# A change to a kernel

A Trainium2 kernel in Tile for eight cores. Each change is traced through the code before it is run; then its result is given, and at the end why.

## The inputs

From the reference program:

~~~python
D_MODEL = 1024
BATCH = 1
SEQ = 1024
DEPTH = 1
CHUNK = 64
MIX_WIDTH = D_MODEL
POOL_WIDTH = MIX_WIDTH // 2
POOL_WINDOWS = (2, 4, 8, 16)
POOL_GROUPS = len(POOL_WINDOWS)
POOL_GROUP_DIM = POOL_WIDTH // POOL_GROUPS
HGRN_WIDTH = MIX_WIDTH - POOL_WIDTH
HGRN_EXPAND = 128
HGRN_HEADS = HGRN_WIDTH // HGRN_EXPAND
HGRN_DK = HGRN_EXPAND
HGRN_DV = HGRN_WIDTH // HGRN_HEADS
IN_COLS = POOL_WIDTH + 4 * HGRN_WIDTH
D_FF = 2816
CONV_WIDTH = 3
LN_EPS = 1e-5
RMS_EPS = 1e-6
ALPHA = (2.0 * DEPTH) ** 0.25
BETA = (8.0 * DEPTH) ** -0.25
kernel_name = "hymba_pool_hgrn2_deepnorm_block"
_first_inputs = setup_float32
_narrow_inputs = setup_float32
~~~

The reference program's inputs, by name, type and shape, before any split over the cores:

~~~text
x: bfloat16 [1, 1024, 1024]
w_in: bfloat16 [1, 1024, 2560]
pool_w: bfloat16 [1, 4, 128, 128]
pool_scale: bfloat16 [1, 512]
hgrn_lb: bfloat16 [2, 512]
hgrn_gnorm: bfloat16 [1, 128]
w_out: bfloat16 [1, 1024, 1024]
ln1_g: bfloat16 [1, 1024]
ln1_b: bfloat16 [1, 1024]
w_up: bfloat16 [1, 1024, 5632]
conv_w: bfloat16 [1, 3, 5632]
conv_b: bfloat16 [1, 5632]
w_down: bfloat16 [1, 2816, 1024]
ln2_g: bfloat16 [1, 1024]
ln2_b: bfloat16 [1, 1024]
~~~

## The kernel

This version passes the check below. Parts that the changes do not touch are left out, as marked.

~~~python
import numpy as np
import ml_dtypes
from concourse import mybir
import concourse.bass as bass
from concourse.kernels.custom_comms.mesh import tile_mesh_allgather_device, tile_mesh_alltoall_device
A = mybir.ActivationFunctionType
O = mybir.AluOpType
BF = mybir.dt.bfloat16
F32 = mybir.dt.float32
U16 = mybir.dt.uint16
ds = bass.ds
G8 = [list(range(8))]
ALPHA = 2.0 ** 0.25
WINDOWS = (2, 4, 8, 16)
NLEV = 5
# ... lines 16 to 18 left out
def _global_consts():
    t = np.arange(128)
    tau = t[:, None]
    tt = t[None, :]
    def span(lo, hi):
        return ((tau > lo) & (tau <= hi)).astype(np.float32)
    r8 = (tt // 8) * 8 + 3
    mats = [np.eye(128, dtype=np.float32), span(r8, tt) - span(tt, r8)]
    masks = [((tau // 8 == tt // 8) & (tau <= tt)).astype(np.float32)]
    for H in (8, 16, 32, 64):
        s0 = (tt // (2 * H)) * 2 * H
        r = s0 + H - 1
        mats.append(np.where(tt > r, span(r, tt), span(tt, r)))
        masks.append(((tau >= s0) & (tau <= r) & (tt > r)).astype(np.float32))
    mats.append((tau <= tt).astype(np.float32))
    mats.append((tau > tt).astype(np.float32))
    return np.concatenate(mats + masks, axis=1).astype(ml_dtypes.bfloat16)
NMAT = 8
def _core_consts():
    out = np.zeros((8, 128, 5 * 128), np.float32)
    t = np.arange(128)
    for c in range(8):
        h, j = c // 2, c % 2
        w = WINDOWS[h]
        tau, tt = t[:, None], t[None, :]
        band = ((tau <= tt) & (tau > tt - w)).astype(np.float32)
        diag = band / w - np.eye(128)
        first = band / np.minimum(tt + 1, w) - np.eye(128)
        cross = ((tau - 128) > tt - w).astype(np.float32) / w
        halo = np.zeros((128, 128), np.float32)
        halo[:16] = cross[112:]
        out[c, :, 0:128] = first if j == 0 else diag
        out[c, :, 128:256] = diag
        out[c, :, 256:384] = cross
        out[c, :, 384:512] = 0.0 if j == 0 else halo
        out[c, :, 512:640] = halo
    return out.astype(ml_dtypes.bfloat16)
def _flags():
    f = np.zeros((8, 128, 2), np.float32)
    for c in range(8):
        f[c, :, 0] = c % 2
    return f
def kernel(tc, ins, outs):
    nc = tc.nc
    V, S, G, T = nc.vector, nc.scalar, nc.gpsimd, nc.tensor
    D = nc.sync
    pid = nc.partition_id()
    h = nc.snap(pid // 2)
    j = nc.snap(pid % 2)
    x, w_in = ins["x"], ins["w_in"]
    gc_d = nc.inline_tensor(_global_consts(), name="gconst")
    cc_d = nc.inline_tensor(_core_consts(), name="cconst")
    fl_d = nc.inline_tensor(_flags(), name="fconst")
    from contextlib import ExitStack
    with ExitStack() as es:
        cp = es.enter_context(tc.sbuf_pool(name="cp", bufs=1))
        wp = es.enter_context(tc.sbuf_pool(name="wp", bufs=2))
        ps = es.enter_context(tc.psum_pool(name="ps", bufs=1))
        xin = [cp.tile([128, 2, 1024], BF, name=f"xin{w}") for w in range(2)]
        xh = [cp.tile([16, 1024], BF, name=f"xh{w}") for w in range(2)]
        gcst = cp.tile([128, (NMAT + NLEV) * 128], BF, name="gcst")
        w_f = cp.tile([128, 8, 128], BF, name="w_f")
        w_qg = cp.tile([128, 8, 256], BF, name="w_qg")
        w_ix = cp.tile([128, 8, 256], BF, name="w_ix")
        lbB = cp.tile([128, 2, 128], BF, name="lbB")
        prm = cp.tile([12, 128], BF, name="prm")
        flg = cp.tile([128, 2], F32, name="flg")
        ccst = cp.tile([128, 5 * 128], BF, name="ccst")
        pw = cp.tile([128, 128], BF, name="pw")
        cw = cp.tile([8, 352], BF, name="cw")
        w_out = cp.tile([128, 8, 512], BF, name="w_outt")
        xres = cp.tile([128, 2, 512], BF, name="xres")
        w_up = cp.tile([128, 2, 8, 352], BF, name="w_upt")
        rowB = cp.tile([128, 4, 512], BF, name="rowB")
        w_dn = cp.tile([128, 8, 3, 512], BF, name="w_dnt")
        wiv = w_in[0].rearrange("(k p) n -> p k n", p=128)
        def load_win(dst, base):
            D.dma_start(out=dst, in_=wiv[:, :, ds(h * 128 + base, 128)])
        def load_x(w):
            off = j * 240 if w == 0 else j * 256 + 496
# ... lines 99 to 119 stand in the diff
        for part in range(2):
            D.dma_start(out=cw[4 * part:4 * part + 3, :], in_=ins["conv_w"][0, :, ds(pid * 352 + 2816 * part, 352)])
            D.dma_start(out=cw[4 * part + 3:4 * part + 4, :], in_=ins["conv_b"][:, ds(pid * 352 + 2816 * part, 352)])
        bulk = []
        def bulk_load(out, in_, lag=2):
            i_ = D.dma_start(out=out, in_=in_)
            if len(bulk) >= lag:
                tc.add_manual_dep(i_.ins, bulk[-lag].ins.name, mybir.DependencyInfo(mybir.DependencyClass.Sync, mybir.DependencyReason.DATA), reason="pace bulk loads")
            bulk.append(i_)
        wov = ins["w_out"][0].rearrange("(k p) n -> p k n", p=128)
        for k in range(0, 8, 4):
            bulk_load(w_out[:, k:k + 4], wov[:, k:k + 4, ds(j * 512, 512)])
        for w in range(2):
# ... lines 133 to 141 stand in the diff
        for r in range(0, 8, 4):
            for m in range(3):
                n = 128 if m < 2 else 96
                bulk_load(w_dn[:n, r:r + 4, m, :], wdv[128 * m:128 * m + n, r:r + 4, ds(j * 512, 512)])
        def mat(k, n=1):
            return gcst[:, k * 128:(k + n) * 128]
        ident = mat(0)
        ones_t = cp.tile([128, 128], BF, name="ones_t")
        V.memset(ones_t[:], 1.0)
        ones_m = ones_t[:]
        def mask(l):
            return gcst[:, (NMAT + l) * 128:(NMAT + l + 1) * 128].bitcast(U16).unsqueeze(1).to_broadcast([128, 2, 128])
# ... lines 154 to 205 stand in the diff
                    T.matmul(pf[:, b], lhsT=xT[:, k, 16 + 128 * b:144 + 128 * b], rhs=w_f[:, k], start=k == 0, stop=k == 7)
            fc = wp.tile([128, 2, 128], F32, name="fc", bufs=1)
            V.tensor_scalar(out=fc[:], in0=pf[:], scalar1=-40.0, scalar2=None, op0=O.max)
            e1 = wp.tile([128, 2, 128], F32, name="e1", bufs=1)
            S.activation(out=e1[:], in_=fc[:], func=A.Exp, scale=-1.0)
            L1 = wp.tile([128, 2, 128], F32, name="L1", bufs=1)
            S.activation(out=L1[:], in_=e1[:], func=A.Ln, bias=1.0)
            le = wp.tile([128, 2, 128], F32, name="le", bufs=1)
            V.tensor_tensor(out=le[:], in0=e1[:], in1=bc2(lbRow), op=O.mult)
            L2 = le
            S.activation(out=L2[:], in_=le[:], func=A.Ln, bias=1.0)
            sn = wp.tile([128, 2, 128], F32, name="sn", bufs=1)
# ... lines 218 to 233 stand in the diff
            S.activation(out=LT[:], in_=eT[:], func=A.Ln, bias=1.0)
# ... lines 235 to 269 stand in the diff
            T.matmul(pn[:, 1], lhsT=mat(7), rhs=lh[:, 1], start=True, stop=True)
            pd1 = ps.tile([128, 2], F32, name="pd1", tag="s1", bufs=4)
            T.matmul(pd1[:, 0:1], lhsT=lh[:, 0], rhs=ones_t[:, 0:1], start=True, stop=False)
            T.matmul(pd1[:, 0:1], lhsT=lh[:, 1], rhs=ones_t[:, 0:1], start=False, stop=True)
            dn = wp.tile([128, 2, 128], F32, name="dn", bufs=1)
# ... lines 275 to 285 stand in the diff
            for b in range(2):
                T.matmul(pS[:], lhsT=kh[:, b], rhs=v[:, b], start=b == 0, stop=b == 1)
# ... lines 288 to 294 stand in the diff
                T.matmul(pe[:, b, :], lhsT=lh[:, b], rhs=mat(1), start=True, stop=True)
            S.activation(out=E[:, 0, 0:256], in_=pe[:].rearrange("p b t -> p (b t)"), func=A.Exp)
            S.activation(out=E[:, 0, 256:512], in_=pe[:].rearrange("p b t -> p (b t)"), func=A.Exp, scale=-1.0)
            for bank in range(1, 4):
                pe = ps.tile([128, 2, 2, 128], F32, name="pe", tag="s1", bufs=4)
                if bank < 3:
                    for b in range(2):
                        T.matmul(pe[:, :, b, :], lhsT=lh[:, b], rhs=mat(2 * bank, 2).rearrange("p (l t) -> p l t", l=2), start=True, stop=True)
                else:
                    for b in range(2):
                        T.matmul(pe[:, 0, b, :], lhsT=lh[:, b], rhs=mat(6), start=True, stop=True)
                    T.matmul(pe[:, 1, 0, :], lhsT=lh[:, 0], rhs=mat(7), start=True, stop=True)
                    T.matmul(pe[:, 1, 1, :], lhsT=lh[:, 1], rhs=mat(6), start=True, stop=False)
                    T.matmul(pe[:, 1, 1, :], lhsT=lh[:, 0], rhs=ones_m, start=False, stop=True)
                S.activation(out=E[:, bank], in_=pe[:].rearrange("p l b t -> p (l b t)"), func=A.Exp)
            x8q = wp.tile([128, 256], BF, name="x8q", bufs=1)
            V.tensor_tensor(out=x8q[:], in0=q2[:], in1=E[:, 0, 0:256], op=O.mult)
            x8k = wp.tile([128, 256], BF, name="x8k", bufs=1)
            V.tensor_tensor(out=x8k[:], in0=kT[:], in1=E[:, 0, 256:512], op=O.mult)
            lev = [(x8k, x8q)]
            for li, H in enumerate((8, 16, 32, 64)):
                X = wp.tile([128, 256], BF, name=f"X{H}", bufs=1)
                Ev = E[:, 1 + li // 2, 256 * (li % 2):256 * (li % 2) + 256].rearrange("p (n s i) -> p n s i", s=2, i=H)
                Xv = X[:].rearrange("p (n s i) -> p n s i", s=2, i=H)
                V.tensor_tensor(out=Xv[:, :, 0], in0=kT[:].rearrange("p (n s i) -> p n s i", s=2, i=H)[:, :, 0], in1=Ev[:, :, 0], op=O.mult)
                V.tensor_tensor(out=Xv[:, :, 1], in0=q2[:].rearrange("p (n s i) -> p n s i", s=2, i=H)[:, :, 1], in1=Ev[:, :, 1], op=O.mult)
                lev.append((X, X))
            qP = wp.tile([128, 256], BF, name="qP", bufs=1)
            V.tensor_tensor(out=qP[:], in0=q2[:], in1=E[:, 3, 0:256], op=O.mult)
            kS = wp.tile([128, 128], BF, name="kS", bufs=1)
# ... lines 325 to 333 stand in the diff
                for b in range(2):
                    T.matmul(pl[:, b], lhsT=a_[:, 128 * b:128 * b + 128], rhs=b_[:, 128 * b:128 * b + 128], start=True, stop=True)
                V.copy_predicated(out=P[:], mask=mask(l), data=pl[:])
            p2 = ps.tile([128, 128], F32, name="p2", tag="s1", bufs=4)
# ... lines 338 to 344 stand in the diff
            T.matmul(pd[:, 1], lhsT=xp[:, 1], rhs=ccst[:, 128:256], start=True, stop=False)
# ... lines 346 to 358 stand in the diff
            sin = wp.tile([128, 128], BF, name="sin")
# ... lines 360 to 369 stand in the diff
                t1 = wp.tile([128, 128], F32, name="t1s", bufs=1)
                V.scalar_tensor_tensor(out=t1[:], in0=ss[:], scalar=dd[:], in1=s0, op0=O.mult, op1=O.add)
                V.scalar_tensor_tensor(out=sin[:], in0=t1[:], scalar=flg[:, 0:1], in1=ss[:], op0=O.mult, op1=O.add)
            po = ps.tile([128, 256], F32, name="po", tag="s1", bufs=4)
            T.matmul(po[:, 0:128], lhsT=v[:, 0], rhs=P[:, 0], start=True, stop=False)
            T.matmul(po[:, 0:128], lhsT=sin[:], rhs=qP[:, 0:128], start=False, stop=True)
            T.matmul(po[:, 128:256], lhsT=v[:, 1], rhs=P[:, 1], start=True, stop=False)
            T.matmul(po[:, 128:256], lhsT=v[:, 0], rhs=P2[:], start=False, stop=False)
            T.matmul(po[:, 128:256], lhsT=sin[:], rhs=qt[:], start=False, stop=True)
            o2 = wp.tile([128, 256], BF, name="o2", bufs=1)
# ... lines 380 to 396 stand in the diff
            sv = wp.tile([128, 2], F32, name=f"sv{nm}")
            V.bn_aggr(out=sv[:], in_=bs[:])
            sr = wp.tile([128, 8, 2], F32, name=f"sr{nm}")
            tile_mesh_allgather_device(tc, sr[:], sv[:], "R p f -> S p R f", replica_groups=G8, stream="n")
            yield
            pr = wp.tile([128, 2, 2], F32, name=f"pr{nm}")
            V.tensor_copy(out=pr[:], in_=sr[:, ds(2 * h, 2), :])
            q = wp.tile([128, 8], F32, name=f"nq{nm}")
            V.tensor_tensor(out=q[:, 0:2], in0=pr[:, 0], in1=pr[:, 1], op=O.add)
            V.tensor_tensor(out=q[:, 2:3], in0=pr[:, 0, 0:1], in1=pr[:, 1, 0:1], op=O.subtract)
            V.tensor_tensor(out=q[:, 3:4], in0=q[:, 2:3], in1=q[:, 2:3], op=O.mult)
            V.scalar_tensor_tensor(out=q[:, 4:5], in0=q[:, 3:4], scalar=0.5, in1=q[:, 1:2], op0=O.mult, op1=O.add)
            V.tensor_scalar(out=q[:, 5:6], in0=q[:, 0:1], scalar1=0.5, scalar2=None, op0=O.mult)
            S.activation(out=q[:, 6:7], in_=q[:, 4:5], func=A.Ln, scale=0.5, bias=eps[:, 1:2])
            S.activation(out=q[:, 7:8], in_=q[:, 6:7], func=A.Exp, scale=-0.5)
            zn = wp.tile([128, 512], BF, name=f"zn{nm}")
            V.tensor_scalar(out=zn[:], in0=z[:], scalar1=q[:, 5:6], scalar2=q[:, 7:8], op0=O.subtract, op1=O.mult)
            res[0] = zn
        def stage2(w, res):
            yrv = res["y", w]
            px = ps.tile([128, 512], F32, name="px", tag="m", bufs=1)
            for a in range(2):
                for hh in range(4):
                    T.matmul(px[:], lhsT=yrv[:, a, 2 * hh:2 * hh + 2, :].rearrange("p r i -> p (r i)"), rhs=w_out[:, 4 * a + hh, :], start=a + hh == 0, stop=a * 4 + hh == 7)
            z = wp.tile([128, 512], F32, name="z", bufs=1)
            V.scalar_tensor_tensor(out=z[:], in0=xres[:, w, :], scalar=ALPHA, in1=px[:], op0=O.mult, op1=O.add)
            r_ = {}
            yield from norm(z, "1", r_)
            zn = r_[0]
            hs = wp.tile([128, 4, 128], BF, name="hs")
            pz = ps.tile([128, 4, 128], BF, name="pz", tag="m", bufs=1)
# ... lines 428 to 434 stand in the diff
            G.tensor_tensor(out=hr[:], in0=zn[:], in1=rowB[:, 0], op=O.mult)
            hr2 = wp.tile([128, 512], F32, name="hr2")
            G.tensor_tensor(out=hr2[:], in0=hr[:], in1=rowB[:, 1], op=O.add)
            res["h", w] = hT
            res["r", w] = hr2
            yield
        tails = {}
        def stage3(w, res):
            hT = res["h", w]
            asend = wp.tile([128, 8, 3, 128], BF, name="asend", bufs=1)
            if True:
                G.memset(asend[96:128, :, 2, :], 0.0)
            accs = {}
            for m in range(3):
                n = 128 if m < 2 else 96
                for part in range(2):
                    pu = ps.tile([128, 512], F32, name="pu", tag="u", bufs=3)
                    for kt in range(8):
                        c_, k = kt // 4, kt % 4
                        rhs = hT[:, :, k, :].rearrange("p (b c) (j i) -> p c j b i", c=2, j=2)[:, c_]
                        T.matmul(pu[:n, :], lhsT=w_up[:, part, kt, 128 * m:128 * m + n], rhs=rhs, start=kt == 0, stop=kt == 7)
                    u = wp.tile([128, 514], BF, name="u", bufs=3)
                    if w == 0:
                        G.memset(u[:n, 0:2], 0.0)
                    else:
                        G.tensor_copy(out=u[:n, 0:2], in_=tails[m, part][:n, :])
                    S.copy(out=u[:n, 2:514], in_=pu[:n, :])
                    if w == 0:
                        tl = cp.tile([128, 2], BF, name=f"tl{m}{part}")
                        G.tensor_copy(out=tl[:n, :], in_=u[:n, 512:514])
                        tails[m, part] = tl
                    m2 = wp.tile([128, 512], BF, name="m2")
                    S.activation(out=m2[:n, :], in_=pu[:n, :], func=A.Identity, scale=cvp(m, part, 2), bias=cvp(m, part, 3))
                    m0 = wp.tile([128, 512], BF, name="m0")
                    (G if part == 1 else V).tensor_scalar(out=m0[:n, :], in0=u[:n, 0:512], scalar1=cvp(m, part, 0), scalar2=None, op0=O.mult)
                    m1 = wp.tile([128, 512], BF, name="m1")
                    V.tensor_scalar(out=m1[:n, :], in0=u[:n, 1:513], scalar1=cvp(m, part, 1), scalar2=None, op0=O.mult)
                    s_ = wp.tile([128, 512], BF, name="s_")
                    V.tensor_tensor(out=s_[:n, :], in0=m2[:n, :], in1=m1[:n, :], op=O.add)
                    ac = wp.tile([128, 512], BF, name=f"ac{part}", bufs=3)
                    V.tensor_tensor(out=ac[:n, :], in0=s_[:n, :], in1=m0[:n, :], op=O.add)
                    accs[m, part] = ac
                    yield
            for m in range(3):
                n = 128 if m < 2 else 96
                ga = wp.tile([128, 512], BF, name="ga")
                S.activation(out=ga[:n, :], in_=accs[m, 0][:n, :], func=A.Gelu_apprx_tanh)
                for jj in range(2):
                    o_ = asend[:n, :, m, 64 * jj:64 * jj + 64].rearrange("p (b c) i -> p b c i", c=2)
                    def dp(t_):
                        return t_[:n, 256 * jj:256 * jj + 256].rearrange("p (b i) -> p b i", b=4).unsqueeze(2).to_broadcast([n, 4, 2, 64])
                    V.tensor_tensor(out=o_, in0=dp(ga), in1=dp(accs[m, 1]), op=O.mult)
                yield
            arv = wp.tile([128, 8, 3, 128], BF, name="arv")
            tile_mesh_alltoall_device(tc, arv[:].rearrange("p r m t -> p r (m t)"), asend[:].rearrange("p r m t -> p r (m t)"), replica_groups=G8, stream="a")
            res["a", w] = arv
            yield
        def stage4(w, res):
            arv, hr2 = res["a", w], res["r", w]
            pz2 = ps.tile([128, 512], F32, name="pz2", tag="m", bufs=1)
            for R in range(8):
                for m in range(3):
                    n = 128 if m < 2 else 96
                    T.matmul(pz2[:], lhsT=arv[:n, R, m, :], rhs=w_dn[:n, R, m, :], start=R + m == 0, stop=R == 7 and m == 2)
            z2 = wp.tile([128, 512], F32, name="z2", bufs=1)
            V.scalar_tensor_tensor(out=z2[:], in0=hr2[:], scalar=ALPHA, in1=pz2[:], op0=O.mult, op1=O.add)
            r_ = {}
            yield from norm(z2, "2", r_)
            zn2 = r_[0]
            o1 = wp.tile([128, 512], BF, name="o1", bufs=1)
            V.tensor_tensor(out=o1[:], in0=zn2[:], in1=rowB[:, 2], op=O.mult)
            ob = wp.tile([128, 512], BF, name="ob")
            V.tensor_tensor(out=ob[:], in0=o1[:], in1=rowB[:, 3], op=O.add)
            oall = wp.tile([128, 8, 512], BF, name="oall", tag="big8")
            tile_mesh_allgather_device(tc, oall[:], ob[:], "R p f -> S p R f", replica_groups=G8, stream="o")
            for jj in range(2):
                dst = outs[0][0, 512 * w + 256 * jj:512 * w + 256 * jj + 256, :].rearrange("(b i) (c n) -> i b c n", b=4, c=2)
                D.dma_start(out=dst, in_=oall[64 * jj:64 * jj + 64].rearrange("p (b c) n -> p b c n", c=2))
            yield
        res = {}
        gens = {}
        stages = {1: stage1, 2: stage2, 3: stage3, 4: stage4}
# ... lines 517 to 536 stand in the diff
            adv(2, 1, 9)
            adv(3, 0, 9)
# ... lines 539 to 543 stand in the diff
~~~

## The check

Each version is built for the chip and then run in the instruction-level simulator with its race detector on. The run must end, and the outputs must be finite and agree with the reference within bounds. A version can fail by a data race, a semaphore race, a deadlock, NaN or inf, wrong values, a read of memory that it has not written, or a refusal by the build. The simulator fills memory that was never written with NaN and refuses most reads of bytes that still belong to an earlier tile. Tile gives a tile its slot at its first write; tiles of one tag take their slots in the order in which the code first writes them, while other ready work may be reordered; a deadlock over slots is found when the kernel is built.

## Change 1, to the kernel above

~~~diff
--- before.py
+++ after.py
@@ -99,21 +99,21 @@
             for b in range(2):
                 D.dma_start(out=xin[w][:, b], in_=x[0, ds(j * 256 + 512 * w + 128 * b, 128), :])
             D.dma_start(out=xh[w][:], in_=x[0, ds(off, 16), :])
+        S.dma_start(out=lbB[:], in_=ins["hgrn_lb"][:, ds(h * 128, 128)].unsqueeze(0).to_broadcast([128, 2, 128]))
         S.dma_start(out=gcst[:, 0:128], in_=gc_d[:, 0:128])
-        S.dma_start(out=lbB[:], in_=ins["hgrn_lb"][:, ds(h * 128, 128)].unsqueeze(0).to_broadcast([128, 2, 128]))
-        S.dma_start(out=prm[0:2, :], in_=ins["hgrn_lb"][:, ds(h * 128, 128)])
-        S.dma_start(out=prm[2:3, :], in_=ins["hgrn_gnorm"][:, :])
-        S.dma_start(out=prm[3:4, :], in_=ins["pool_scale"][:, ds(h * 128, 128)])
-        S.dma_start(out=prm[4:8, :], in_=ins["ln1_g"][0, ds(j * 512, 512)].rearrange("(k p) -> k p", p=128))
-        S.dma_start(out=prm[8:12, :], in_=ins["ln1_b"][0, ds(j * 512, 512)].rearrange("(k p) -> k p", p=128))
-        S.dma_start(out=flg[:], in_=fl_d[ds(pid, 1), :, :].rearrange("o p f -> (o p) f"))
         load_x(0)
         load_win(w_f[:], 1024)
+        D.dma_start(out=prm[0:2, :], in_=ins["hgrn_lb"][:, ds(h * 128, 128)])
+        D.dma_start(out=prm[2:3, :], in_=ins["hgrn_gnorm"][:, :])
+        D.dma_start(out=prm[3:4, :], in_=ins["pool_scale"][:, ds(h * 128, 128)])
+        D.dma_start(out=prm[4:8, :], in_=ins["ln1_g"][0, ds(j * 512, 512)].rearrange("(k p) -> k p", p=128))
+        D.dma_start(out=prm[8:12, :], in_=ins["ln1_b"][0, ds(j * 512, 512)].rearrange("(k p) -> k p", p=128))
+        load_win(w_ix[:, :, 0:128], 1536)
+        D.dma_start(out=gcst[:, 128:], in_=gc_d[:, 128:])
         load_win(w_qg[:, :, 0:128], 512)
-        D.dma_start(out=gcst[:, 128:], in_=gc_d[:, 128:])
-        load_win(w_ix[:, :, 0:128], 1536)
         load_win(w_qg[:, :, 128:256], 2048)
         load_win(w_ix[:, :, 128:256], 0)
+        D.dma_start(out=flg[:], in_=fl_d[ds(pid, 1), :, :].rearrange("o p f -> (o p) f"))
         D.dma_start(out=ccst[:], in_=cc_d[ds(pid, 1), :, :].rearrange("o p f -> (o p) f"))
         D.dma_start(out=pw[:], in_=ins["pool_w"][0, ds(h, 1), :, :].rearrange("o p f -> (o p) f"))
         load_x(1)
@@ -133,9 +133,9 @@
             for jj in range(2):
                 bulk_load(xres[64 * jj:64 * jj + 64, w, :], x[0, ds(h * 64 + 512 * w + 256 * jj, 64), ds(j * 512, 512)])
         wuv = ins["w_up"][0].rearrange("(k p) n -> p k n", p=128)
-        for k in range(0, 8, 4):
+        for k in range(0, 8, 2):
             for part in range(2):
-                bulk_load(w_up[:, part, k:k + 4], wuv[:, k:k + 4, ds(pid * 352 + 2816 * part, 352)])
+                bulk_load(w_up[:, part, k:k + 2], wuv[:, k:k + 2, ds(pid * 352 + 2816 * part, 352)])
         for k, nm in enumerate(("ln1_g", "ln1_b", "ln2_g", "ln2_b")):
             bulk_load(rowB[:, k, :], ins[nm][:, ds(j * 512, 512)].to_broadcast([128, 512]))
         wdv = ins["w_down"][0].rearrange("(r f) n -> f r n", f=352)
@@ -154,52 +154,62 @@
         eps = cp.tile([128, 3], F32, name="eps")
         V.memset(eps[:, 0:1], 1e-6)
         V.memset(eps[:, 1:2], 1e-5)
+        warm = cp.tile([1, 8], F32, name="warm")
         S.preload_act_table_set("natural_log_exp_and_others")
-        pp = ps.tile([128, 64], BF, name="pp", tag="m", bufs=1)
-        T.transpose(pp[:, 0:12], prm[:, :], ident[0:12, 0:12])
-        for m in range(3):
-            n = 128 if m < 2 else 96
-            T.transpose(pp[0:n, 16 + 8 * m:24 + 8 * m], cw[:, 128 * m:128 * m + n], ident[0:8, 0:8])
+        S.activation(out=warm[:, 0:3], in_=eps[0:1, 0:3], func=A.Exp)
+        def dense(n):
+            pw_ = ps.tile([128, 512], F32, name="pwarm", tag="u", bufs=3)
+            for _ in range(n):
+                T.matmul(pw_[:, 0:128], lhsT=ones_m, rhs=ones_m, start=True, stop=True)
+        def bc2(ap):
+            return ap.unsqueeze(1).to_broadcast([128, 2, 128])
+        lr_ = cp.tile([128, 4, 128], F32, name="lrow")
+        lbr = cp.tile([128, 2, 128], F32, name="lbr")
+        lw_ = cp.tile([128, 3, 128], F32, name="lw_")
+        lbRow, omlRow = lbr[:, 0], lbr[:, 1]
         prmT = cp.tile([128, 40], F32, name="prmT")
-        V.memset(prmT[:], 0.0)
-        V.tensor_copy(out=prmT[:, 0:12], in_=pp[:, 0:12])
-        V.tensor_copy(out=prmT[:, 16:32], in_=pp[:, 16:32])
-        V.tensor_copy(out=prmT[0:96, 32:40], in_=pp[0:96, 32:40])
+        lq = cp.tile([128, 6], F32, name="lq")
+        l1mlb = lq[:, 4:5]
+        def lb_rows():
+            V.tensor_tensor(out=lr_[:, 0], in0=lbB[:, 1], in1=lbB[:, 0], op=O.subtract)
+            V.tensor_scalar(out=lr_[:, 1], in0=lr_[:, 0], scalar1=40.0, scalar2=None, op0=O.min)
+            V.tensor_scalar(out=lw_[:, 0], in0=lr_[:, 0], scalar1=-1.0, scalar2=40.0, op0=O.mult, op1=O.min)
+            S.activation(out=lr_[:, 2], in_=lr_[:, 1], func=A.Exp)
+            S.activation(out=lw_[:, 1], in_=lw_[:, 0], func=A.Exp)
+            S.activation(out=lr_[:, 3], in_=lr_[:, 2], func=A.Ln, bias=1.0)
+            S.activation(out=lw_[:, 2], in_=lw_[:, 1], func=A.Ln, bias=1.0)
+            S.activation(out=lbr[:, 0], in_=lr_[:, 3], func=A.Exp, scale=-1.0)
+            S.activation(out=lbr[:, 1], in_=lw_[:, 2], func=A.Exp, scale=-1.0)
+        def params():
+            pp = ps.tile([128, 16], BF, name="pp", tag="m", bufs=1)
+            T.transpose(pp[:, 0:12], prm[:, :], ident[0:12, 0:12])
+            V.tensor_copy(out=prmT[:, 0:12], in_=pp[:, 0:12])
+            V.tensor_tensor(out=lq[:, 0:1], in0=prmT[:, 0:1], in1=prmT[:, 1:2], op=O.subtract)
+            V.tensor_scalar(out=lq[:, 1:2], in0=lq[:, 0:1], scalar1=40.0, scalar2=None, op0=O.min)
+            S.activation(out=lq[:, 2:3], in_=lq[:, 1:2], func=A.Exp)
+            S.activation(out=lq[:, 3:4], in_=lq[:, 2:3], func=A.Ln, bias=1.0)
+            V.tensor_scalar(out=lq[:, 4:5], in0=lq[:, 3:4], scalar1=-1.0, scalar2=None, op0=O.mult)
+        cwT = cp.tile([128, 24], F32, name="cwT")
+        def conv_params():
+            pp = ps.tile([128, 24], BF, name="ppc", tag="m", bufs=1)
+            for m in range(3):
+                n = 128 if m < 2 else 96
+                T.transpose(pp[0:n, 8 * m:8 * m + 8], cw[:, 128 * m:128 * m + n], ident[0:8, 0:8])
+            V.tensor_copy(out=cwT[:, 0:16], in_=pp[:, 0:16])
+            V.tensor_copy(out=cwT[0:96, 16:24], in_=pp[0:96, 16:24])
         def cvp(m, part, k):
             n = 128 if m < 2 else 96
-            return prmT[0:n, 16 + 8 * m + 4 * part + k:16 + 8 * m + 4 * part + k + 1]
-        lq = cp.tile([128, 6], F32, name="lq")
-        V.tensor_tensor(out=lq[:, 0:1], in0=prmT[:, 0:1], in1=prmT[:, 1:2], op=O.subtract)
-        V.tensor_scalar(out=lq[:, 1:2], in0=lq[:, 0:1], scalar1=40.0, scalar2=None, op0=O.min)
-        S.activation(out=lq[:, 2:3], in_=lq[:, 1:2], func=A.Exp)
-        S.activation(out=lq[:, 3:4], in_=lq[:, 2:3], func=A.Ln, bias=1.0)
-        V.tensor_scalar(out=lq[:, 4:5], in0=lq[:, 3:4], scalar1=-1.0, scalar2=None, op0=O.mult)
-        l1mlb = lq[:, 4:5]
-        lr_ = cp.tile([128, 4, 128], F32, name="lrow")
-        lbr = cp.tile([128, 2, 128], F32, name="lbr")
-        V.tensor_tensor(out=lr_[:, 0], in0=lbB[:, 1], in1=lbB[:, 0], op=O.subtract)
-        V.tensor_scalar(out=lr_[:, 1], in0=lr_[:, 0], scalar1=40.0, scalar2=None, op0=O.min)
-        S.activation(out=lr_[:, 2], in_=lr_[:, 1], func=A.Exp)
-        S.activation(out=lr_[:, 3], in_=lr_[:, 2], func=A.Ln, bias=1.0)
-        S.activation(out=lbr[:, 0], in_=lr_[:, 3], func=A.Exp, scale=-1.0)
-        lw_ = cp.tile([128, 3, 128], F32, name="lw_")
-        V.tensor_scalar(out=lw_[:, 0], in0=lr_[:, 0], scalar1=-1.0, scalar2=40.0, op0=O.mult, op1=O.min)
-        S.activation(out=lw_[:, 1], in_=lw_[:, 0], func=A.Exp)
-        S.activation(out=lw_[:, 2], in_=lw_[:, 1], func=A.Ln, bias=1.0)
-        S.activation(out=lbr[:, 1], in_=lw_[:, 2], func=A.Exp, scale=-1.0)
-        lbRow, omlRow = lbr[:, 0], lbr[:, 1]
-        def bc2(ap):
-            return ap.unsqueeze(1).to_broadcast([128, 2, 128])
+            return cwT[0:n, 8 * m + 4 * part + k:8 * m + 4 * part + k + 1]
         st_state = {}
         def stage1(w, res):
             xT = wp.tile([128, 8, 272], BF, name="xT")
-            pts = []
             for b in range(2):
                 pt = ps.tile([128, 8, 128], BF, name="pt", tag="s1", bufs=4)
                 for k in range(8):
                     T.transpose(pt[:, k, :], xin[w][:, b, 128 * k:128 * k + 128], ident)
                 V.tensor_copy(out=xT[:, 0:4, 16 + 128 * b:144 + 128 * b], in_=pt[:, 0:4])
                 S.copy(out=xT[:, 4:8, 16 + 128 * b:144 + 128 * b], in_=pt[:, 4:8])
+            yield "xT"
             pf = ps.tile([128, 2, 128], F32, name="pf", tag="s1", bufs=4)
             for b in range(2):
                 for k in range(8):
@@ -218,16 +228,14 @@
             G.tensor_tensor(out=sn[:], in0=fc[:], in1=L1[:], op=O.add)
             lh = wp.tile([128, 2, 128], BF, name="lh", bufs=1)
             V.tensor_tensor(out=lh[:], in0=L2[:], in1=L1[:], op=O.subtract)
-            yield
+            yield "f"
             pfT = ps.tile([128, 256], F32, name="pfT", tag="s1", bufs=4)
             for k in range(8):
                 T.matmul(pfT[:], lhsT=w_f[:, k], rhs=xT[:, k, 16:272], start=k == 0, stop=k == 7)
+            if w == 0:
+                params()
             fcT = wp.tile([128, 256], F32, name="fcT", bufs=1)
             V.tensor_scalar(out=fcT[:], in0=pfT[:], scalar1=-40.0, scalar2=None, op0=O.max)
-            pqg = ps.tile([128, 2, 256], F32, name="pqg", tag="s1", bufs=4)
-            for z in range(2):
-                for k in range(8):
-                    T.matmul(pqg[:, z], lhsT=w_qg[:, k, 128 * z:128 * z + 128], rhs=xT[:, k, 16:272], start=k == 0, stop=k == 7)
             eT = wp.tile([128, 256], F32, name="eT", bufs=1)
             S.activation(out=eT[:], in_=fcT[:], func=A.Exp, scale=-1.0)
             LT = eT
@@ -235,35 +243,14 @@
             sT = wp.tile([128, 256], F32, name="sT", bufs=1)
             G.tensor_tensor(out=sT[:], in0=fcT[:], in1=LT[:], op=O.add)
             kT = wp.tile([128, 256], BF, name="kT", bufs=1)
+            pi = ps.tile([128, 256], F32, name="pi", tag="s1", bufs=4)
+            for b in range(2):
+                for k in range(8):
+                    T.matmul(pi[:, 128 * b:128 * b + 128], lhsT=xT[:, k, 16 + 128 * b:144 + 128 * b], rhs=w_ix[:, k, 0:128], start=k == 0, stop=k == 7)
+            v = wp.tile([128, 2, 128], BF, name="v", bufs=1)
+            S.copy(out=v[:].rearrange("p b t -> p (b t)"), in_=pi[:])
             S.activation(out=kT[:], in_=sT[:], func=A.Exp, scale=-1.0, bias=l1mlb)
-            qc = wp.tile([128, 512], F32, name="qc", bufs=1)
-            V.tensor_scalar(out=qc[:], in0=pqg[:].rearrange("p z t -> p (z t)"), scalar1=-40.0, scalar2=None, op0=O.max)
-            S.activation(out=qc[:], in_=qc[:], func=A.Exp, scale=-1.0)
-            S.activation(out=qc[:], in_=qc[:], func=A.Ln, bias=1.0)
-            S.activation(out=qc[:], in_=qc[:], func=A.Exp, scale=-1.0)
-            qs = qc[:].rearrange("p (z t) -> p z t", z=2)
-            q2 = wp.tile([128, 256], BF, name="q2", bufs=1)
-            V.tensor_tensor(out=q2[:], in0=pqg[:, 0], in1=qs[:, 0], op=O.mult)
-            gate = wp.tile([128, 256], BF, name="gate")
-            V.scalar_tensor_tensor(out=gate[:], in0=pqg[:, 1], scalar=prmT[:, 2:3], in1=qs[:, 1], op0=O.mult, op1=O.mult)
-            yield
-            pth = ps.tile([128, 8, 16], BF, name="pth", tag="s1", bufs=4)
-            for k in range(8):
-                T.transpose(pth[:, k, :], xh[w][:, 128 * k:128 * k + 128], ident[0:16, 0:16])
-            V.tensor_copy(out=xT[:, :, 0:16], in_=pth[:])
-            pix = ps.tile([128, 2, 256], F32, name="pix", tag="s1", bufs=4)
-            for z in range(2):
-                for b in range(2):
-                    for k in range(8):
-                        T.matmul(pix[:, z, 128 * b:128 * b + 128], lhsT=xT[:, k, 16 + 128 * b:144 + 128 * b], rhs=w_ix[:, k, 128 * z:128 * z + 128], start=k == 0, stop=k == 7)
-            vx = wp.tile([128, 4, 128], BF, name="vx", bufs=1)
-            V.tensor_copy(out=vx[:].rearrange("p a b -> p (a b)"), in_=pix[:].rearrange("p a b -> p (a b)"))
-            v, xp = vx[:, 0:2], vx[:, 2:4]
-            pxh = ps.tile([16, 128], F32, name="pxh", tag="s1", bufs=4)
-            for k in range(8):
-                T.matmul(pxh[:], lhsT=xT[:, k, 0:16], rhs=w_ix[:, k, 128:256], start=k == 0, stop=k == 7)
-            xph = wp.tile([16, 128], BF, name="xph")
-            V.tensor_copy(out=xph[:], in_=pxh[:])
+            yield "i"
             pn = ps.tile([128, 2, 128], F32, name="pn", tag="s1", bufs=4)
             T.matmul(pn[:, 0], lhsT=mat(7), rhs=lh[:, 0], start=True, stop=False)
             T.matmul(pn[:, 0], lhsT=ones_m, rhs=lh[:, 1], start=False, stop=True)
@@ -275,11 +262,14 @@
             V.tensor_tensor(out=dn[:], in0=pn[:], in1=sn[:], op=O.subtract)
             en = dn
             S.activation(out=en[:], in_=dn[:], func=A.Exp)
-            kh = wp.tile([128, 2, 128], BF, name="kh", bufs=1)
-            V.tensor_tensor(out=kh[:], in0=en[:], in1=bc2(omlRow), op=O.mult)
             snd = wp.tile([128, 130], BF, name="snd")
             dt_ = wp.tile([128, 1], F32, name="dt_")
             S.activation(out=dt_[:], in_=pd1[:, 0:1], func=A.Exp)
+            kh = wp.tile([128, 2, 128], BF, name="kh", bufs=1)
+            V.tensor_tensor(out=kh[:], in0=en[:], in1=bc2(omlRow), op=O.mult)
+            pq = ps.tile([128, 256], F32, name="pq", tag="s1", bufs=4)
+            for k in range(8):
+                T.matmul(pq[:], lhsT=w_qg[:, k, 0:128], rhs=xT[:, k, 16:272], start=k == 0, stop=k == 7)
             V.tensor_copy(out=snd[:, 128:129], in_=dt_[:])
             V.tensor_tensor(out=snd[:, 129:130], in0=dt_[:], in1=snd[:, 128:129], op=O.subtract)
             pS = ps.tile([128, 128], F32, name="pS", tag="s1", bufs=4)
@@ -288,7 +278,14 @@
             V.tensor_copy(out=snd[:, 0:128], in_=pS[:])
             srv = wp.tile([128, 8, 130], BF, name="srv")
             tile_mesh_allgather_device(tc, srv[:], snd[:], "R p f -> S p R f", replica_groups=G8, stream="st")
-            yield
+            qc = wp.tile([128, 256], F32, name="qc", bufs=1)
+            V.tensor_scalar(out=qc[:], in0=pq[:], scalar1=-40.0, scalar2=None, op0=O.max)
+            S.activation(out=qc[:], in_=qc[:], func=A.Exp, scale=-1.0)
+            S.activation(out=qc[:], in_=qc[:], func=A.Ln, bias=1.0)
+            S.activation(out=qc[:], in_=qc[:], func=A.Exp, scale=-1.0)
+            q2 = wp.tile([128, 256], BF, name="q2", bufs=1)
+            V.tensor_tensor(out=q2[:], in0=pq[:], in1=qc[:], op=O.mult)
+            yield "st"
             E = wp.tile([128, 4, 512], BF, name="E", bufs=1)
             pe = ps.tile([128, 2, 128], F32, name="pe", tag="s1", bufs=4)
             for b in range(2):
@@ -325,9 +322,10 @@
             V.tensor_tensor(out=kS[:], in0=kT[:, 0:128], in1=E[:, 3, 256:384], op=O.mult)
             qt = wp.tile([128, 128], BF, name="qt", bufs=1)
             V.tensor_tensor(out=qt[:], in0=q2[:, 128:256], in1=E[:, 3, 384:512], op=O.mult)
-            yield
+            yield "X"
             P = wp.tile([128, 2, 128], BF, name="P")
             G.memset(P[:], 0.0)
+            pls = []
             for l in range(NLEV):
                 pl = ps.tile([128, 2, 128], F32, name="pl", tag="s1", bufs=4)
                 a_, b_ = lev[l]
@@ -338,7 +336,34 @@
             T.matmul(p2[:], lhsT=kS[:], rhs=qP[:, 128:256], start=True, stop=True)
             P2 = wp.tile([128, 128], BF, name="P2", bufs=1)
             S.copy(out=P2[:], in_=p2[:])
-            yield
+            yield "sc"
+            pg = ps.tile([128, 256], F32, name="pg", tag="s1", bufs=4)
+            for k in range(8):
+                T.matmul(pg[:], lhsT=w_qg[:, k, 128:256], rhs=xT[:, k, 16:272], start=k == 0, stop=k == 7)
+            gc_ = wp.tile([128, 256], F32, name="gc_", bufs=1)
+            V.tensor_scalar(out=gc_[:], in0=pg[:], scalar1=-40.0, scalar2=None, op0=O.max)
+            S.activation(out=gc_[:], in_=gc_[:], func=A.Exp, scale=-1.0)
+            S.activation(out=gc_[:], in_=gc_[:], func=A.Ln, bias=1.0)
+            S.activation(out=gc_[:], in_=gc_[:], func=A.Exp, scale=-1.0)
+            gate = wp.tile([128, 256], BF, name="gate")
+            V.scalar_tensor_tensor(out=gate[:], in0=pg[:], scalar=prmT[:, 2:3], in1=gc_[:], op0=O.mult, op1=O.mult)
+            yield "g"
+            pth = ps.tile([128, 8, 16], BF, name="pth", tag="s1", bufs=4)
+            for k in range(8):
+                T.transpose(pth[:, k, :], xh[w][:, 128 * k:128 * k + 128], ident[0:16, 0:16])
+            V.tensor_copy(out=xT[:, :, 0:16], in_=pth[:])
+            pxp = ps.tile([128, 2, 128], F32, name="pxp", tag="s1", bufs=4)
+            for b in range(2):
+                for k in range(8):
+                    T.matmul(pxp[:, b], lhsT=xT[:, k, 16 + 128 * b:144 + 128 * b], rhs=w_ix[:, k, 128:256], start=k == 0, stop=k == 7)
+            pxh = ps.tile([16, 128], F32, name="pxh", tag="s1", bufs=4)
+            for k in range(8):
+                T.matmul(pxh[:], lhsT=xT[:, k, 0:16], rhs=w_ix[:, k, 128:256], start=k == 0, stop=k == 7)
+            xp = wp.tile([128, 2, 128], BF, name="xp", bufs=1)
+            S.copy(out=xp[:], in_=pxp[:])
+            xph = wp.tile([16, 128], BF, name="xph")
+            S.copy(out=xph[:], in_=pxh[:])
+            yield "xp"
             pd = ps.tile([128, 2, 128], F32, name="pd", tag="s1", bufs=4)
             T.matmul(pd[:, 0], lhsT=xp[:, 0], rhs=ccst[:, 0:128] if w == 0 else ccst[:, 128:256], start=True, stop=False)
             T.matmul(pd[:, 0], lhsT=xph[:], rhs=ccst[0:16, 384:512] if w == 0 else ccst[0:16, 512:640], start=False, stop=True)
@@ -346,13 +371,14 @@
             T.matmul(pd[:, 1], lhsT=xp[:, 0], rhs=ccst[:, 256:384], start=False, stop=True)
             dT = wp.tile([128, 2, 128], BF, name="dT", bufs=1)
             S.copy(out=dT[:], in_=pd[:])
+            yield "pd"
             py = ps.tile([128, 256], F32, name="py", tag="s1", bufs=4)
             T.matmul(py[:], lhsT=pw[:], rhs=dT[:].rearrange("p b t -> p (b t)"), start=True, stop=True)
             ysend = wp.tile([128, 8, 2, 64], BF, name="ysend")
             def dup(ap):
                 return ap.rearrange("p (b i) -> p b i", b=4).unsqueeze(2).to_broadcast([128, 4, 2, 64])
             V.tensor_scalar(out=ysend[:, :, 0, :].rearrange("p (b c) i -> p b c i", c=2), in0=dup(py[:]), scalar1=prmT[:, 3:4], scalar2=None, op0=O.mult)
-            yield
+            yield "py"
             sv2 = wp.tile([128, 2, 130], BF, name="sv2")
             V.tensor_copy(out=sv2[:], in_=srv[:, ds(2 * h, 2), :])
             s0, s1 = sv2[:, 0, 0:128], sv2[:, 1, 0:128]
@@ -360,10 +386,6 @@
             dd = wp.tile([128, 1], F32, name="dd")
             if w == 0:
                 V.tensor_scalar(out=sin[:], in0=s0, scalar1=flg[:, 0:1], scalar2=None, op0=O.mult)
-                V.tensor_tensor(out=dd[:], in0=sv2[:, 1, 128:129], in1=sv2[:, 1, 129:130], op=O.add)
-                ss = wp.tile([128, 128], F32, name="ss")
-                V.scalar_tensor_tensor(out=ss[:], in0=s0, scalar=dd[:], in1=s1, op0=O.mult, op1=O.add)
-                st_state["S"] = ss
             else:
                 ss = st_state["S"]
                 V.scalar_tensor_tensor(out=dd[:], in0=sv2[:, 0, 128:129], scalar=-1.0, in1=sv2[:, 0, 129:130], op0=O.add, op1=O.add)
@@ -380,17 +402,23 @@
             S.activation(out=o2[:], in_=po[:], func=A.Square)
             pm = ps.tile([128, 256], F32, name="pm", tag="s1", bufs=4)
             T.matmul(pm[:], lhsT=ones_m, rhs=o2[:], start=True, stop=True)
+            yield "po"
             lr = wp.tile([128, 256], F32, name="lr", bufs=1)
             S.activation(out=lr[:], in_=pm[:], func=A.Ln, scale=1.0 / 128, bias=eps[:, 0:1])
             rs = wp.tile([128, 256], F32, name="rs", bufs=1)
             S.activation(out=rs[:], in_=lr[:], func=A.Exp, scale=-0.5)
             t2 = wp.tile([128, 256], BF, name="t2", bufs=1)
-            V.tensor_tensor(out=t2[:], in0=po[:], in1=rs[:], op=O.mult)
-            V.tensor_tensor(out=ysend[:, :, 1, :].rearrange("p (b c) i -> p b c i", c=2), in0=dup(t2[:]), in1=dup(gate[:]), op=O.mult)
+            V.tensor_tensor(out=t2[:], in0=po[:], in1=gate[:], op=O.mult)
+            V.tensor_tensor(out=ysend[:, :, 1, :].rearrange("p (b c) i -> p b c i", c=2), in0=dup(t2[:]), in1=dup(rs[:]), op=O.mult)
             yrv = wp.tile([128, 2, 8, 64], BF, name="yrv")
             tile_mesh_alltoall_device(tc, yrv[:], ysend[:], "R p S a i -> S p a R i", replica_groups=G8, stream="y")
             res["y", w] = yrv
-            yield
+            if w == 0:
+                V.tensor_tensor(out=dd[:], in0=sv2[:, 1, 128:129], in1=sv2[:, 1, 129:130], op=O.add)
+                ss = wp.tile([128, 128], F32, name="ss")
+                V.scalar_tensor_tensor(out=ss[:], in0=s0, scalar=dd[:], in1=s1, op0=O.mult, op1=O.add)
+                st_state["S"] = ss
+            yield "y"
         def norm(z, nm, res):
             bs = wp.tile([128, 6], F32, name=f"bs{nm}")
             V.bn_stats(out=bs[:], in_=z[:])
@@ -428,7 +456,10 @@
             for k in range(4):
                 T.transpose(pz[:, k], zn[:, 128 * k:128 * k + 128], ident)
             for k in range(4):
-                V.tensor_scalar(out=hs[:, k], in0=pz[:, k], scalar1=prmT[:, 4 + k:5 + k], scalar2=prmT[:, 8 + k:9 + k], op0=O.mult, op1=O.add)
+                if k % 2 == 0:
+                    V.tensor_scalar(out=hs[:, k], in0=pz[:, k], scalar1=prmT[:, 4 + k:5 + k], scalar2=prmT[:, 8 + k:9 + k], op0=O.mult, op1=O.add)
+                else:
+                    S.activation(out=hs[:, k], in_=pz[:, k], func=A.Identity, scale=prmT[:, 4 + k:5 + k], bias=prmT[:, 8 + k:9 + k])
             hT = wp.tile([128, 8, 4, 128], BF, name="hT", tag="big8")
             tile_mesh_allgather_device(tc, hT[:].rearrange("p r k t -> p r (k t)"), hs[:].rearrange("p k t -> p (k t)"), "R p f -> S p R f", replica_groups=G8, stream="h")
             hr = wp.tile([128, 512], BF, name="hr", bufs=1)
@@ -517,20 +548,27 @@
         def adv(st, w, n=1):
             if (st, w) not in gens:
                 gens[st, w] = stages[st](w, res)
-            for _ in range(n):
-                next(gens[st, w], None)
+            if isinstance(n, str):
+                while next(gens[st, w]) != n:
+                    pass
+            else:
+                for _ in range(n):
+                    next(gens[st, w], None)
         E_ = mybir.EngineType
         with tc.manual_schedule(engines={E_.PE, E_.Activation, E_.DVE}):
-            adv(1, 0, 4)
-            adv(1, 1, 1)
-            adv(1, 0, 2)
-            adv(1, 1, 1)
-            adv(1, 0, 9)
-            adv(1, 1, 2)
+            lb_rows()
+            dense(50)
+            adv(1, 0, "y")
+            adv(1, 1, "f")
             adv(2, 0, 1)
-            adv(1, 1, 2)
+            conv_params()
+            adv(1, 1, "st")
             adv(2, 0, 9)
-            adv(1, 1, 9)
+            adv(1, 1, "py")
+            adv(3, 0, 1)
+            adv(1, 1, "po")
+            adv(3, 0, 1)
+            adv(1, 1, "y")
             adv(3, 0, 1)
             adv(2, 1, 1)
             adv(3, 0, 2)
@@ -539,5 +577,6 @@
             adv(3, 1, 9)
             adv(4, 0, 1)
             adv(3, 1, 9)
+            S.preload_act_table_set("natural_log_exp_and_others")
             adv(4, 0, 9)
             adv(4, 1, 9)
~~~

### Trace

1. Hunks in order.
- Loads: `lbB` moves ahead of `gcst`; `prm` and `flg` go from the ACT queue to SP; `w_ix`, `gcst[:, 128:]` and `w_qg` are reordered.
- `w_up` is loaded in pieces of two k instead of four.
- Setup: new `warm` [1, 8] and an activation from `eps` into it; `dense` (tag "u"); `lb_rows`, `params` and `conv_params` (tag "m"); new `cwT` [128, 24]; `cvp` reads `cwT`.
- Stage 1: `pqg` and `pix` are split into `pq`, `pg`, `pi`, `pxp` (tag "s1"); `vx` becomes `v` and `xp`; `qc` is halved and `gc_` added; yields get names.
- Pool tail and state: `ss` moves behind the "y" exchange; `t2` takes `gate` first, then `rs`.
- Stage 2: odd k of `hs` goes to ScalarE.
- Driver: `adv` accepts a name; new stage order; a second table preload.

2. Loads. `load_x` and `load_win` keep their destinations. `prm` rows 0:2, 2:3, 3:4, 4:8, 8:12 cover all 12 partitions. `w_up[:, part, k:k + 2]` with k = 0, 2, 4, 6 and two parts makes 8 loads covering k 0..7, the same bytes as before. Does a consumer depend on the issuing queue? The Trainium skill's DMA page orders DMAs by completion semaphore only, and Tile generates the semaphores from tile accesses. This closes.

3. Setup, the added activation. The lines are consecutive in the diff:
`eps = cp.tile([128, 3], F32, name="eps")`
`V.memset(eps[:, 0:1], 1e-6)`
`V.memset(eps[:, 1:2], 1e-5)`
`warm = cp.tile([1, 8], F32, name="warm")`
`S.preload_act_table_set("natural_log_exp_and_others")`
`S.activation(out=warm[:, 0:3], in_=eps[0:1, 0:3], func=A.Exp)`.
The operand is partition 0, columns 0, 1 and 2, bytes 0 to 12 of the row. The memsets write columns 0 and 1, bytes 0 to 8. Who writes column 2? The tile is created on the first quoted line, so no earlier line, shown or left out, can name it. Between creation and the read there are two memsets only, and the hunk has no gap. `cp` has bufs=1 and `eps` has its own name, so no earlier tile in the slot supplies a value under this name. A later write, if one existed, would follow the read in program order and could not feed it.

4. Is that column read anywhere in the passing code shown? The reads are `bias=eps[:, 1:2]` in `norm` and `bias=eps[:, 0:1]` in stage 1. Column 2 was unused, so the passing version never met the gap. The new activation is the first reader. Bytes 8 to 12 of partition 0 are never-written memory, filled with NaN by the simulator. `warm` itself is read by nothing shown, so no output would carry the NaN; the fault is the read itself, which the check names as a failure.

5. `dense(50)`. `pw_` is [128, 512] F32, one bank of tag "u". Every matmul writes columns 0:128 with start=True from `ones_t`, which a memset fills. Nothing reads it, so its slot frees after the last matmul. `pu` later uses three slots of the tag. Does this hold a slot for ever? No reader is owed, so it closes.

6. `lb_rows` and `params`. `lbB` is loaded whole; `lr_[:, 0]` to `lr_[:, 3]` and `lw_[:, 0]` to `lw_[:, 2]` are each written before read; `lbr[:, 0]` and `lbr[:, 1]` are both written before stage 1, because `lb_rows()` precedes `adv(1, 0, "y")`. `params()` runs at w == 0 before `kT` reads `l1mlb`. It transposes `prm` into `pp[:, 0:12]` and copies exactly those 12 columns. `prmT` is now read at 2:3, 3:4 and 4..11 only. Closed by `V.tensor_copy(out=prmT[:, 0:12], in_=pp[:, 0:12])`.

7. `conv_params`. m = 0 fills `pp[0:128, 0:8]`, m = 1 fills 8:16, m = 2 fills rows 0:96 of 16:24. The copies take `[:, 0:16]` and `[0:96, 16:24]`. `cvp(2, ...)` slices rows 0:96, so the unwritten rows 96:128 are never touched. The driver runs it before the first `adv(3, 0, 1)`. Closes, in contrast with step 3: here the read range matches the written range.

8. Slots of "s1", four banks, in written order: pt, pt, pf, pfT, pi, pn, pd1, pq, pS, pe four times, pl five times, p2, pg, pth, pxp, pxh, pd, py, po, pm. It is enough that every tile loses its last reader before the fourth later tile is first written. `pq` is followed by pS, pe, pe, pe; its last reader `q2` stands before the first `pe`. `pxp` and `pxh` are copied before `pd`. `po` is followed by `pm` alone; `t2` reads it before any further "s1" tile, and the `adv(3, 0, 1)` between "po" and "y" of w = 1 uses tag "u". No cycle over these slots. Tag "m" (one bank): pp, px, ppc, pz, px, pz, pz2, pz2; each is read before the next, `px` by `z` inside the first `adv(2, 0, 1)`.

9. Named yields run xT, f, i, st, X, sc, g, xp, pd, py, po, y. The driver asks for "y" on w = 0, then f, st, py, po, y on w = 1, all forward. `st_state["S"]` is set before `yield "y"` of w = 0, ahead of w = 1's read. Closes.

10. `t2 = po * gate`, then times `rs`: the same product with one bf16 rounding placed elsewhere. `po` is the only PSUM input, so the operands are legal by the Trainium skill's PSUM page. `xT[:, :, 0:16]` is written from `pth` before `pxh` reads it; earlier matmuls use 16:272 and 16 + 128b onward.

11. `hs`: VectorE and ScalarE both read one bank, `pz`, 1024 bytes per partition. The Trainium skill's PSUM page counts read against read on one bank and quadrant as a collision. Tile serialises two engines on one bank within a tensor, so the pair is ordered. The fp32 `[P, 1]` scale and bias are legal for an ACTIVATE. Closes.

12. Weighing. One fault remains, and it is certain on every schedule: the warm-up activation reads `eps[0:1, 2:3]`, which no line writes. It sits in the setup and depends only on two short memsets and a table load, so it comes before the outputs exist. No build-time refusal or slot cycle was found ahead of it in the printed lines. The NaN would also show in `warm`, but its cause and the first event is the unwritten read. The forecast is a failure by reading never-written memory.

Verdict before the run: it reads memory that it has not written, or goes out of bounds (chance of passing: 7 in 100).

### Result

The version read memory that it had not written, or went out of bounds.

~~~text
concourse.bass_interp.WorkerFailure: Worker process crashed during simulation: 1 (exit code 1), 2 (exit code 1), 3 (exit code 1), 4 (exit code 1), 5 (exit code 1), 6 (exit code 1), 7 (exit code 1), 8 (exit code 1)
Worker 1 raised RuntimeError: Attempt to read data for sbuf tensor eps_213 (id: 26) accessed memory that's partially uninitialized
(The other workers' errors are in this exception's `raised`, and on stderr.)
~~~

## Trying a fix

Steps 3, 4 and 12 of the trace found this fault. The message names `eps_213`, the [128, 3] tile `eps`, as partially uninitialized: columns 0 and 1 are set by memsets, column 2 by nothing, and the new `warm` activation reads 0:3. A repair must keep that read within the two written columns.

~~~diff
--- before.py
+++ after.py
@@ -157,5 +157,5 @@
         warm = cp.tile([1, 8], F32, name="warm")
         S.preload_act_table_set("natural_log_exp_and_others")
-        S.activation(out=warm[:, 0:3], in_=eps[0:1, 0:3], func=A.Exp)
+        S.activation(out=warm[:, 0:2], in_=eps[0:1, 0:2], func=A.Exp)
         def dense(n):
             pw_ = ps.tile([128, 512], F32, name="pwarm", tag="u", bufs=3)
~~~

The activation now reads only `eps[0:1, 0:2]`, both written by memsets, and `warm` has no reader. The patch adds no tile, slot or instruction. The remaining risk is a second fault that the crash hid: the new stage order, the split tiles of tag "s1", the exchanges, or the rounding in `t2`. The trace closed each of these on the printed lines, so a pass is likely. Chance of passing: 85 in 100.

The patched version passed the check.

The run confirms that the narrowed warm-up read no longer meets unwritten bytes, and that the rest of the change passes with it (not run on a chip). The patch cures the fault and gives up only a third warm-up value that nothing printed uses. The forecast says "The trace closed each of these", but no step examined the exchanges' operands; the pass covers them in the simulator. Its sentence that a repair must keep the read within the two written columns is too strict: a write of `eps[0:1, 2:3]` before the activation would also remove the unwritten read. The printed code shows no other such read.

## Why change 1 failed

A read of memory that no line has written can fail the check, as this one did, whether or not the result is used; that rule comes from the check and the message. Before the change, the printed code read only the two columns that the memsets fill.

By the code, a chip would only compute Exp of whatever bytes lie there and store it where no printed line reads. Likely only the checker objects.

The trace in hindsight. The forecast was right, by the real cause. Step 3 decided it by setting the two memset columns against the three columns read.

Step 6 is false where it says that `prmT` is read at 2:3, 3:4 and 4..11 only: `params()` also reads `prmT[:, 0:1]` and `prmT[:, 1:2]` to form `lq[:, 0:1]`. The copy into `prmT[:, 0:12]` stands before that read and covers both columns, so the conclusion stands.

The pass of the patched version, which keeps the rest of the change, settles in the simulator the doubts of steps 5 to 11. No second fault showed.

To carry over. When an instruction reads a tile, even a warm-up whose result is unused, compare the partitions and columns it reads with those that earlier lines write, since a tile's declared shape may include bytes that nothing fills.
